# A change to a kernel

A Trainium2 kernel in Tile. Each change is traced through the code before it is run; then its result is given, and at the end why.

## The inputs

From the reference program:

~~~python
D_MODEL = 1024
BATCH = 1
SEQ = 1024
DEPTH = 2
N_A = DEPTH // 2
N_B = DEPTH - N_A
CHUNK = 64
LEFT_CHUNKS = 8
BAND = (LEFT_CHUNKS + 1) * CHUNK
PAD = LEFT_CHUNKS * CHUNK
D_RNN = D_MODEL
LRU_BLOCKS = 8
LRU_BW = D_RNN // LRU_BLOCKS
CONV_W = 4
LRU_C = 8.0
N_HEADS = 16
HEAD_DIM = D_MODEL // N_HEADS
MAX_REL = 2 * CHUNK
MIN_REL = -(CHUNK - 1)
NREL = MAX_REL - MIN_REL + 1
D_FF = 4 * D_MODEL
EPS = 1e-6
kernel_name = 'yoco_rglru_chunk_relbias_hybrid'
_drawn_inputs = setup_inputs
def setup_inputs(seed: int = 0) -> dict:
    key = jax.random.key(seed)
    ks = jax.random.split(key, 24)
    f32 = jnp.float32
    def nrm(k, shape, fan_in):
        return jax.random.normal(k, shape, f32) * (fan_in ** -0.5)
    def gain(k, shape):
        return 1.0 + 0.05 * jax.random.normal(k, shape, f32)
    x = jax.random.normal(ks[0], (BATCH, SEQ, D_MODEL), f32)
    a_norm = gain(ks[1], (N_A, D_MODEL))
    a_w_in = nrm(ks[2], (N_A, D_MODEL, 2 * D_RNN), D_MODEL)
    a_conv_w = nrm(ks[3], (N_A, CONV_W, D_RNN), CONV_W)
    a_conv_b = 0.01 * jax.random.normal(ks[4], (N_A, D_RNN), f32)
    a_w_gate = nrm(ks[5], (N_A, LRU_BLOCKS, LRU_BW, 2 * LRU_BW), LRU_BW)
    a_b_gate = 0.01 * jax.random.normal(ks[6], (N_A, LRU_BLOCKS, 2 * LRU_BW), f32)
    u = jax.random.uniform(ks[7], (N_A, D_RNN), f32, 0.9, 0.999)
    base = u ** (1.0 / LRU_C)
    a_lambda = jnp.log(base) - jnp.log1p(-base)
    a_w_out = nrm(ks[8], (N_A, D_RNN, D_MODEL), D_RNN)
    kv_norm = gain(ks[9], (D_MODEL,))
    w_kv = nrm(ks[10], (D_MODEL, 2 * N_HEADS * HEAD_DIM), D_MODEL)
    k_norm = gain(ks[11], (HEAD_DIM,))
    b_norm = gain(ks[12], (N_B, D_MODEL))
    b_w_q = nrm(ks[13], (N_B, D_MODEL, N_HEADS * HEAD_DIM), D_MODEL)
    b_q_norm = gain(ks[14], (N_B, HEAD_DIM))
    b_rel_bias = 0.1 * jax.random.normal(ks[15], (N_B, N_HEADS, NREL), f32)
    b_w_o = nrm(ks[16], (N_B, N_HEADS * HEAD_DIM, D_MODEL), N_HEADS * HEAD_DIM)
    mlp_norm = gain(ks[17], (DEPTH, D_MODEL))
    w_up = nrm(ks[18], (DEPTH, D_MODEL, D_FF), D_MODEL)
    w_down = nrm(ks[19], (DEPTH, D_FF, D_MODEL), D_FF)
    return {'x': x, 'a_norm': a_norm, 'a_w_in': a_w_in, 'a_conv_w': a_conv_w,
            'a_conv_b': a_conv_b, 'a_w_gate': a_w_gate, 'a_b_gate': a_b_gate,
            'a_lambda': a_lambda, 'a_w_out': a_w_out, 'kv_norm': kv_norm, 'w_kv': w_kv,
            'k_norm': k_norm, 'b_norm': b_norm, 'b_w_q': b_w_q, 'b_q_norm': b_q_norm,
            'b_rel_bias': b_rel_bias, 'b_w_o': b_w_o, 'mlp_norm': mlp_norm,
            'w_up': w_up, 'w_down': w_down}
def setup_inputs(seed=0):
    import zlib
    import numpy as np
    out = dict(_drawn_inputs(seed))
    spreads = {}
    factors = {'a_b_gate': 8.0,
     'kv_norm': 5.237,
     'k_norm': 8.0,
     'b_norm': 8.0,
     'b_q_norm': 8.0,
     'b_rel_bias': 8.0}
    for name, (base, spread) in spreads.items():
        noise = np.random.default_rng([zlib.crc32(name.encode()), seed]).standard_normal(out[name].shape)
        drawn = base * np.exp(spread * noise) if base else spread * noise
        out[name] = __import__('jax').numpy.asarray(drawn.astype(out[name].dtype))
    for name, factor in factors.items():
        out[name] = (out[name] * factor).astype(out[name].dtype)
    return out
~~~

## The kernel

This version passes the check below. Parts that the changes do not touch are left out, as marked.

~~~python
import heapq
import itertools
from contextlib import ExitStack
import concourse.bass as bass
import concourse.tile as tile
from concourse import mybir
from concourse._compat import with_exitstack
from concourse.masks import make_identity
F32 = mybir.dt.float32
F32R = mybir.dt.float32r
AF = mybir.ActivationFunctionType
ALU = mybir.AluOpType
P = 128
T = 1024
D = 1024
NF = 8
H2 = 512
NH = 16
HD = 64
EPS = 1e-6
NG = 66
NS = 10
NRAW = 8
NW = 16
NB = 7
NX = 4
NRAW_A = 3
NW_A = 10
BANKS = {"pj": 2, "tp": 3, "po": 1, "sc": 2}
PIN = 0
WARM = 12
START = 48
SLACK = 14
ROWS = 2
FR = 0.9
LAT = 0.3
C_DMA = 3.8
C_ISSUE = 0.55
C_MOVE = 2.4
DEFER = 3
JP = 2
SC = (2.5, 5.0)
AHEAD = 1
ET = mybir.EngineType
ENG = (ET.PE, ET.Activation, ET.DVE, ET.Pool, ET.SP)
NQ = 16
MASK = 1e30
V_AN, V_CW, V_CB, V_BR, V_BI, V_LAM, V_KVN, V_BN, V_MN = 0, 1, 5, 6, 7, 8, 9, 10, 11
NVEC = 13
def c_act(n):
    return 0.05 + n * 0.0009
def c_dve(n):
    return 0.07 + n * 0.00105
def c_pool(n):
    return 0.02 + n * 0.0012
class Plan:
    def __init__(self, rate=2400):
        self.rate = rate
        self.now = self.t = self.loaded = 0.0
        self.queue, self.count, self.busy = [], 0, {}
    def use(self, engine, cost):
        self.busy[engine] = max(self.busy.get(engine, 0.0), self.t) + cost
        return self.busy[engine] + LAT
    def pe(self, columns):
        self.now = max(self.now, self.t) + columns / self.rate
        return self.now + LAT
    def load(self, words):
        self.loaded = max(self.loaded, self.t + 1.6) + words / 704
        return self.loaded + 1.1
    def start(self, chain, t=None):
        self.count += 1
        heapq.heappush(self.queue, (max(self.t, self.now) if t is None else t, self.count, chain))
    def step(self):
        self.t, _, chain = heapq.heappop(self.queue)
        y = next(chain, None)
        if isinstance(y, float):
            self.start(chain, y)
        elif y is not None:
            y.wait(chain)
    def flush(self):
        while self.queue and self.queue[0][0] <= self.now:
            self.step()
    def idle(self):
        if not self.queue:
            return False
        self.now = max(self.now, self.queue[0][0])
        return True
    def run(self, until=None):
        while self.queue and (until is None or until.at is None):
            self.step()
class Flag:
    def __init__(self, plan):
        self.plan, self.at, self.waiting = plan, None, []
    def is_set(self, t):
        return self.at is not None and self.at <= t
    def set(self, t):
        self.at = t
        for chain in self.waiting:
            self.plan.start(chain, t)
    def wait(self, chain):
        if self.at is None:
            self.waiting.append(chain)
        else:
            self.plan.start(chain, max(self.at, self.plan.t))
class Sema:
    def __init__(self, plan, n):
        self.plan, self.times, self.waiting = plan, [0.0] * n, []
    def free(self, t):
        return bool(self.times) and min(self.times) <= t
    def take(self):
        self.times.remove(min(self.times))
    def release(self, t):
        if self.waiting:
            self.plan.start(self.waiting.pop(0), t)
        else:
            self.times.append(t)
    def wait(self, chain):
        if self.times:
            t = min(self.times)
            self.times.remove(t)
            self.plan.start(chain, max(t, self.plan.t))
        else:
            self.waiting.append(chain)
# ... lines 124 to 140 left out
):
    nc = tc.nc
    act, dve, pool, pe = nc.scalar, nc.vector, nc.gpsimd, nc.tensor
    cp = ctx.enter_context(tc.tile_pool(name="cp", bufs=1))
    tp = ctx.enter_context(tc.tile_pool(name="tp", bufs=12))
    kp = ctx.enter_context(tc.tile_pool(name="kp", bufs=1))
    gp = ctx.enter_context(tc.tile_pool(name="gp", bufs=NG))
    dp = ctx.enter_context(tc.tile_pool(name="dp", bufs=1, space=bass.MemoryType.DRAM))
    first_stage = ExitStack()
    rp = first_stage.enter_context(tc.tile_pool(name="rpa", bufs=NRAW_A))
    wp = first_stage.enter_context(tc.tile_pool(name="wpa", bufs=NW_A))
    bp = first_stage.enter_context(tc.tile_pool(name="bp", bufs=NB))
    pair_stage = ExitStack()
    xp = pair_stage.enter_context(tc.tile_pool(name="xp", bufs=NX, side="right"))
    ps2 = first_stage.enter_context(tc.tile_pool(name="ps2", bufs=4, space=bass.MemoryType.PSUM))
# ... lines 156 to 158 left out
    def nm(s):
        cnt[0] += 1
        return f"{s}_{cnt[0]}"
    def gf(s="g"):
        return gp.tile([P, H2], F32, tag="g", name=nm(s))
    def gr(s="r"):
        return gp.tile([P, H2], F32R, tag="g", name=nm(s))
    def sf(w=H2, s="s"):
        return sp.tile([P, w], F32, tag="s", name=nm(s))
    def bf(s="b", dt=F32):
        return bp.tile([P, T], dt, tag="b", name=nm(s))
    def xf(s="x"):
        return xp.tile([P, T], F32, tag="x", name=nm(s))
    def bank2():
        return ps2.tile([P, T], F32, tag="p", name=nm("p"))
    def rawf():
        return rp.tile([P, H2], F32, tag="raw", name=nm("raw"))
    def wr(s="w"):
        return wp.tile([P, H2], F32R, tag="w", name=nm(s))
    def blocks4(t):
        return t.rearrange("p (k m) -> p k m", k=4)
    def tiny():
        return tp.tile([P, 1], F32, tag="t", name=nm("t"))
    def bank(tag=None):
        if tag is None:
            tag = ("pj", "tp", "sc", "pj", "tp", "sc", "po", "sc")[ring[0] % 8]
            ring[0] += 1
        return ps1.tile([P, H2], F32, tag=tag, name=nm(tag), bufs=BANKS[tag])
    def hs(h):
        return slice(h * H2, (h + 1) * H2)
    early = [PIN]
    def dma(dst, src):
        ins = nc.sync.dma_start(dst, src)
        if early[0]:
            early[0] -= 1
            tc.keep_in_program_order(ins)
    vec = cp.tile([P, NVEC, NF], F32, name="vec")
    hn = cp.tile([P, 2], F32, name="hn")
    onesr = kp.tile([P, P], F32R, name="onesr")
    pool.memset(onesr.bitcast(F32), 1.0)
    ones = onesr.bitcast(F32)
    eps = cp.tile([P, 1], F32, name="eps")
    pool.memset(eps, EPS)
    bdiag = kp.tile([P, P], F32R, name="bdiag")
# ... lines 203 to 205 left out
    ident = kp.tile([P, P], F32, name="ident")
# ... lines 207 to 209 left out
    WOE = dve
# ... lines 211 to 218 left out
    def fetch():
        if fetched[0] == len(wlist):
            return
        src, gain, eng = wlist[fetched[0]]
        fetched[0] += 1
        raws = []
        for x in range(2):
            raw = blocks4(rawf())
            dma(raw, src[:, 4 * x : 4 * x + 4, :])
            raws.append(raw)
        loading.append((raws, gain, eng))
    def prepared():
        raws, gain, eng = loading.pop(0)
        parts = []
        for x, raw in enumerate(raws):
# ... lines 234 to 241 left out
            eng.tensor_tensor(wl, raw, wh.bitcast(F32), ALU.subtract)
            yield ("pool", c_pool(2 * H2)) if eng is pool else ("dve", c_dve(H2))
            parts.append((wh, wl))
        ready.append(parts)
    def prep():
        for _ in prepared():
            pass
    def next_w(late=False):
        while len(ready) < (1 if late else 2) and fetched[0] + len(loading) > 0:
            if not loading:
                if fetched[0] == len(wlist):
                    break
                fetch()
            prep()
        while len(loading) < AHEAD and fetched[0] < len(wlist):
            fetch()
        return ready.pop(0)
    def begin_later():
        wlist[:] = later
        fetched[0] = 0
        fetch()
        prep()
        fetch()
    def wparts(w, k):
        wh, wl = w[k // 4]
        return wh[:, k % 4, :], wl[:, k % 4, :]
    def mm(ps, wp_, xp, start, stop, more=False):
        (wh, wl), (xh, xl) = wp_, xp
        pe.matmul(ps, lhsT=wh, rhs=xh, start=start, stop=False, skip_group_check=more)
        pe.matmul(ps, lhsT=wh, rhs=xl, start=False, stop=False, skip_group_check=more)
        pe.matmul(ps, lhsT=wl, rhs=xh, start=False, stop=stop, skip_group_check=more)
    def mm3(ps, w, xs, half, span=None):
        n = len(xs)
        for k in range(n) if span is None else span:
            mm(ps, wparts(w, k), xs[k][half], k == 0, k == n - 1)
    def split(src, gain=None, where=gr):
        h = where("h")
        l = where("l")
        if gain is None:
            act.activation(h, src, AF.Copy)
            dve.tensor_tensor(l, src, h.bitcast(F32), ALU.subtract)
        else:
            act.activation(h, src, AF.Copy, scale=gain)
            dve.scalar_tensor_tensor(l, src, gain, h.bitcast(F32), ALU.mult, ALU.subtract)
        return h, l
    def lnexp():
        tc.keep_in_program_order(act.preload_act_table_set("natural_log_exp_and_others"))
    def parts(a):
        h = sp.tile([P, H2], F32R, tag="s", name=nm("ah"))
        act.activation(h, a, AF.Copy)
        l = sp.tile([P, H2], F32R, tag="s", name=nm("al"))
        dve.tensor_tensor(l, a, h.bitcast(F32), ALU.subtract)
        return h, l
    def sums(s, a):
        pe.matmul(s, lhsT=onesr, rhs=a[0], start=True, stop=False)
        pe.matmul(s, lhsT=onesr, rhs=a[1], start=False, stop=True)
    def newton(r, ssum, n):
        t = sf()
        act.activation(t, r, AF.Square, scale=(0.5 / n) ** 0.5)
        dve.scalar_tensor_tensor(t, ssum, n * EPS, t, ALU.add, ALU.mult)
        dve.scalar_tensor_tensor(r, t, 1.5, r, ALU.subtract, ALU.mult)
    class Norm:
        def __init__(self):
            self.acc = [None, None]
        def add(self, half, x, eng=dve, sq=None):
            q = gf("acc") if self.acc[half] is None else sf()
            if sq is None:
                act.activation(q, x, AF.Square)
            else:
                sq.tensor_tensor(q, x, x, ALU.mult)
            if self.acc[half] is None:
                self.acc[half] = q
            else:
                eng.tensor_tensor(self.acc[half], self.acc[half], q, ALU.add)
        def rneg(self, half):
            s = bank("tp" if half else "po")
            sums(s, parts(self.acc[half]))
            r = gf("rneg")
            act.activation(r, s, AF.Ln, scale=1.0 / D, bias=eps)
            act.activation(r, r, AF.Exp, scale=-0.5)
            newton(r, s, D)
            return r
    lnexp()
    plan = Plan(2260)
    R = [None, None]
    X = [[None, None] for _ in range(NF)]
    gq = cp.tile([P, 1], F32, name="gq")
    gk = cp.tile([P, 1], F32, name="gk")
    lam = vec[:, V_LAM, :]
    gneg = cp.tile([P, NF], F32, name="gneg")
    sps = cp.tile([P, NF], F32, name="sps")
    sp4 = cp.tile([P, NF], F32, name="sp4")
    sp8 = cp.tile([P, NF], F32, name="sp8")
    e0 = cp.tile([P, NF], F32, name="e0")
    e1 = cp.tile([P, NF], F32, name="e1")
    e2 = cp.tile([P, NF], F32, name="e2")
    def constants():
        def small(f, *args, **kw):
            f(*args, **kw)
            return plan.use("dve", 0.2)
        def aside(f, *args, **kw):
            f(*args, **kw)
            return plan.use("pool", 0.25)
# ... lines 345 to 366 left out
    def a_(n):
        return 0.2 + n * 0.00086
    def d_(n):
        return 0.16 + n * 0.00106
    def p_(n):
        return 0.1 + n * 0.0024
    TABLE = 1.3
    def flags(*shape):
        return {x: Flag(plan) for x in itertools.product(*(range(n) for n in shape))}
# ... lines 376 to 381 left out
    Y = [[None, None] for _ in range(NF)]
# ... lines 383 to 391 left out
    IN_G = (2, 3)
    def load_half(i, y):
        raw = blocks4(rawf())
        dma(raw, wsrc[i][:, 4 * y : 4 * y + 4, :])
        plan.start(split_half(i, y, raw), plan.load(4 * P))
# ... lines 397 to 406 left out
        last = plan.use("dve", d_(H2))
# ... lines 408 to 410 left out
        def token_block(k, h):
            xin[k, h] = gf("x")
            dma(xin[k, h], xT[k, :, hs(h)])
            arrived[k, h].set(plan.load(H2))
# ... lines 415 to 432 left out
    def gate_weights():
        yield arrived[NF - 1, 1]
        for n in range(NF):
# ... lines 436 to 438 left out
            graw = rp.tile([P, 2 * P], F32, tag="graw", name=nm("graw"), bufs=2)
# ... lines 440 to 462 left out
    def rstd(h):
# ... lines 464 to 466 left out
        ss = bank2()[:, hs(h)]
        pe.matmul(ss, lhsT=ones, rhs=xsq[0, h], start=True, stop=True)
        yield plan.pe(5 * H2)
        bs.release(plan.t)
# ... lines 471 to 480 left out
        last = plan.use("dve", d_(H2))
# ... lines 482 to 484 left out
        last = plan.use("dve", d_(H2))
        bs.release(last)
        normal[h,].set(last)
    def part(k, h):
        yield gained[0,]
        yield arrived[k, h]
        x = xin[k, h]
        hi, lo = gr("h"), gr("l")
        g = gneg[:, k : k + 1]
        act.activation(hi, x, AF.Copy, scale=g)
        X[k][h] = (hi, lo)
        yield plan.use("act", a_(H2))
        dve.scalar_tensor_tensor(lo, x, g, hi.bitcast(F32), ALU.mult, ALU.subtract)
        parted[k, h].set(plan.use("dve", d_(H2)))
    def scale(ps):
        yield plan.now + LAT
        for h in range(2):
            yield normal[h,]
            dve.tensor_tensor(ps[:, hs(h)], ps[:, hs(h)], R[h], ALU.mult)
            last = plan.use("dve", d_(H2))
        yield last
# ... lines 506 to 543 left out
        last = plan.use("act", a_(T))
# ... lines 545 to 558 left out
        last = plan.use("dve", 2 * d_(T))
# ... lines 560 to 567 left out
        last = plan.use("pool", p_(T))
# ... lines 569 to 571 left out
        last = plan.use("dve", 2.9)
# ... lines 573 to 581 left out
        last = plan.use("act", a_(T) + TABLE)
# ... lines 583 to 586 left out
        last = plan.use("dve", d_(T))
# ... lines 588 to 595 left out
        last = plan.use("dve", 2 * d_(H2))
# ... lines 597 to 614 left out
    def tensor():
# ... lines 616 to 633 left out
        for kind, n in order:
            if kind == "p":
# ... lines 636 to 639 left out
                for e in range(2):
# ... lines 641 to 643 left out
                    for h in range(2):
                        mm(ps[:, hs(h)], (gw[0][:, e, :], gw[1][:, e, :]), (ch[:, hs(h)], cl[:, hs(h)]), True, True)
                        yield plan.pe(3 * H2) - LAT
                bs.release(plan.now)
# ... lines 648 to 653 left out
            i = widx[n + NF * (kind == "r")]
            yield from block(ps, i, X, allk, True, True)
            plan.start((conv if kind == "r" else gate)(n, ps))
        for _ in range(NG - 4 * NF - 4):
# ... lines 658 to 660 left out
        for j in range(2):
            yield pss
            ahead[j] = bank2()
            yield from block(ahead[j], widx["out", j], Y, range(NF - 2), True, False)
        for j in range(2):
            yield from block(ahead[j], widx["out", j], Y, range(NF - 2, NF - 1), False, False)
        for j in range(NF - 2):
            if j in ahead:
                ps = ahead[j]
                yield from block(ps, widx["out", j], Y, range(NF - 1, NF), False, True)
            else:
                yield pss
                ps = bank2()
                yield from block(ps, widx["out", j], Y, allk, True, True)
            plan.start(o1.result(j, ps))
        last = {}
# ... lines 677 to 742 left out
    FIRST_W = []
    A11, A12, A21, A22 = range(4)
    class Out:
        def __init__(self, resid, mg=None, keep=None):
            self.resid, self.mg, self.keep = resid, mg, keep
            self.norm = Norm()
            self.XR = [[None, None] for _ in range(NF)]
            self.XS = [[None, None] for _ in range(NF)]
            self.XT = [[None] * 4 for _ in range(7)]
            self.rr = [None, None]
        def first(self, ps, j, h, xo=None):
            if xo is None:
                xo = sf()
                dma(xo, self.resid[j, :, hs(h)])
            xt = gf("xr")
            dve.tensor_tensor(xt, ps, xo, ALU.add)
            self.XR[j][h] = xt
        def last(self, j, h):
# ... lines 761 to 765 left out
            dma(self.keep[j, :, hs(h)], xt)
            self.XS[j][h] = True
            if j >= NF - 2:
                return
# ... lines 770 to 796 left out
        def scratch(self):
            return sf()
        def square(self):
            return sf()
        def pair(self):
            return tuple(sp.tile([P, H2], F32R, tag="s", name=nm("a")) for _ in range(2))
        def r(self, h):
            if self.rr[h] is None:
                self.rr[h] = self.norm.rneg(h)
            return self.rr[h]
        def whole(self, Z, j0):
            for j in range(j0, NF - 2):
                w = next_w()
                for h in range(2):
                    ps = bank()
                    mm3(ps, w, Z, h)
                    self.first(ps, j, h)
                    self.last(j, h)
# ... lines 815 to 830 left out
        def __init__(self, resid, mg, keep):
            super().__init__(resid, mg, keep)
            self.came = flags(NF)
            self.made = flags(NF)
            self.first = flags(NF // 2)
            self.xs, self.turn, self.acc = {}, flags(NF + 1), None
            self.turn[0,].set(0.0)
        def scratch(self):
            return gf("sc")
        def square(self):
            return gf("sq")
        def pair(self):
            return gr("ah"), gr("al")
        def loads(self):
            for j in range(NF):
                yield out_y[max(0, NF - 3),] if j < 2 else self.made[j - 2,]
                if j < NF - 2:
                    yield bs
                    self.xs[j] = bf("xr")
                else:
                    yield xs
                    self.xs[j] = xf("xr")
                dma(self.xs[j], self.resid[j])
                self.came[j,].set(plan.load(T))
# ... lines 855 to 935 left out
    def wload(src):
        raw = rawf()
        dma(raw, src)
        return raw
    def wsplit(raw):
        wh, wl = wr("wh"), wr("wl")
        act.activation(wh, raw, AF.Copy)
        dve.tensor_tensor(wl, raw, wh.bitcast(F32), ALU.subtract)
        return blocks4(wh), blocks4(wl)
    def up_weights(layer, q):
        raw = [wload(w_up[layer, q, x]) for x in range(4)]
        return raw, (wsplit(raw[A11]), wsplit(raw[A12])), wsplit(raw[A22])
    def up_sums(raw):
        pool.tensor_tensor(raw[A11], raw[A11], raw[A21], ALU.add)
        pool.tensor_tensor(raw[A21], raw[A21], raw[A22], ALU.add)
        s1 = wsplit(raw[A21])
        pool.tensor_tensor(raw[A22], raw[A22], raw[A11], ALU.add)
        s2 = wsplit(raw[A22])
        pool.tensor_tensor(raw[A12], raw[A12], raw[A22], ALU.add)
        return s1, s2
    def up_first(layer):
        raw = [wload(w_up[layer, 0, x]) for x in range(4)]
        a11, a12 = wsplit(raw[A11]), wsplit(raw[A12])
        pool.tensor_tensor(raw[A11], raw[A11], raw[A21], ALU.add)
        pool.tensor_tensor(raw[A21], raw[A21], raw[A22], ALU.add)
        s1 = wsplit(raw[A21])
        pool.tensor_tensor(raw[A21], raw[A22], raw[A11], ALU.add)
        pool.tensor_tensor(raw[A12], raw[A12], raw[A21], ALU.add)
        return a11, a12, s1, raw[A21], raw[A12], raw[A11], raw[A22]
    def product(o, ps, n, w, start, depth=range(4)):
        for i in depth:
            mm(
                ps, (w[0][:, i, :], w[1][:, i, :]), o.XT[n][i],
                start and i == 0, i == 3, not start and len(depth) == 4,
            )
    class Begin:
# ... lines 972 to 984 left out
        def x(self, j, h):
            return self.o.XR[j][h]
        def act(self, *args, **kw):
            act.activation(*args, **kw)
            return self.plan.use("act", a_(H2))
        def sub(self, out, a, b, op=ALU.subtract):
            dve.tensor_tensor(out, a, b, op)
            return self.plan.use("dve", d_(H2))
        def stt(self, *args):
            dve.scalar_tensor_tensor(*args)
            return self.plan.use("dve", d_(H2))
        def wsplit(self, name, raw, *after):
            for flag in after:
                yield flag
            wh, wl = wr("wh"), wr("wl")
            yield self.act(wh, raw, AF.Copy)
            last = self.sub(wl, raw, wh.bitcast(F32))
            self.w[name] = blocks4(wh), blocks4(wl)
            self.split[name].set(last)
        def parts(self, n, src, gain=None):
            h, l = gr("h"), gr("l")
            if gain is None:
                yield self.act(h, src, AF.Copy)
                last = self.sub(l, src, h.bitcast(F32))
            else:
                yield self.act(h, src, AF.Copy, scale=gain)
                last = self.stt(l, src, gain, h.bitcast(F32), ALU.mult, ALU.subtract)
            self.o.XT[n][3] = h, l
            self.part[n].set(last)
        def plain(self, n, j, *after):
            yield self.came[j]
            for flag in after:
                yield flag
            yield from self.parts(n, self.x(*j), self.g[j[0]])
# ... lines 1019 to 1033 left out
        def sixth(self):
            yield self.part[5]
            yield self.split["s4"]
            yield self.stt(self.b12, self.x(7, 1), self.g[7], self.b12, ALU.mult, ALU.subtract)
            yield from self.parts(6, self.b12)
        def square(self, n, j, h, *after):
            yield self.came[j, h]
            for flag in after:
                yield flag
            q = self.o.square()
            yield self.act(q, self.x(j, h), AF.Square)
            if j == 7:
                yield self.sq[h]
            acc = self.o.norm.acc[h]
            self.sq[n].set(self.sub(acc, acc, q, ALU.add))
        def lows(self, h, *after):
            yield self.sq[2 + h]
            for flag in after:
                yield flag
            acc = self.o.norm.acc[h]
            ah, al = self.o.pair()
            yield self.act(ah, acc, AF.Copy)
            last = self.sub(al, acc, ah.bitcast(F32))
            self.ah[h] = ah, al
            self.low[h].set(last)
        def rneg(self, h):
            yield self.summed[h]
            s = self.ss[h]
            r = gf("rneg")
            yield self.act(r, s, AF.Ln, scale=1.0 / D, bias=eps)
            yield self.act(r, r, AF.Exp, scale=-0.5)
            t = self.o.square()
            yield self.act(t, r, AF.Square, scale=(0.5 / D) ** 0.5)
            yield self.stt(t, s, D * EPS, t, ALU.add, ALU.mult)
            self.stt(r, t, 1.5, r, ALU.subtract, ALU.mult)
            self.o.rr[h] = r
        def outer(self):
            get, c = self.get, self.c
            yield self.step["z0"]
            c["11"] = get()
            yield self.act(c["11"], self.z, AF.Copy)
            self.step["c11"].set(self.plan.t)
            yield self.step["v"]
            self.sub(c["11"], self.v, c["11"], ALU.add)
        def outer2(self):
            get, c = self.get, self.c
            yield self.step["y"]
            c["22"], c["12"] = get(), get()
            yield self.act(c["22"], self.y, AF.Copy)
            yield self.step["z5"]
            last = self.sub(c["12"], self.z, c["22"], ALU.add)
            self.step["c12"].set(last)
            yield self.step["w"]
            self.sub(c["12"], self.p, c["12"], ALU.add)
            yield self.step["z6"]
            self.sub(c["22"], self.z, c["22"], ALU.add)
        def product(self, ps, n, name, start, depth=range(4)):
            w = self.w[name]
            for i in depth:
                mm(
                    ps, (w[0][:, i, :], w[1][:, i, :]), self.o.XT[n][i],
                    start and i == 0, i == 3, not start,
                )
            return self.plan.pe(3 * H2 * len(depth)) - LAT
        def sums(self):
            for h in range(2):
                if self.ss[h] is None and self.low[h].is_set(self.plan.now):
                    self.ss[h] = bank("tp" if h else "po")
                    sums(self.ss[h], self.ah[h])
                    self.summed[h].set(self.plan.pe(2 * H2))
        def tensor(self, ends):
# ... lines 1105 to 1109 left out
            for ps, n, w in ((self.z, 0, "a11"), (self.v, 1, "a12"), (self.y, 4, "s1")):
                yield self.product(ps, n, w, True, early)
            for ps, n, w, done in ((self.z, 0, "a11", "z0"), (self.v, 1, "a12", "v"), (self.y, 4, "s1", "y")):
                yield self.part[n]
                yield self.product(ps, n, w, True, late)
                step[done].set(plan.now + LAT)
            self.sums()
# ... lines 1117 to 1133 left out
        def loads(self):
            yield self.plan.t
            self.raw = [wload(w_up[self.layer, 1, x]) for x in range(4)]
            for x in range(4):
                last = self.plan.load(H2)
            yield last
            yield from self.wsplit("n11", self.raw[A11], self.part[6])
            yield from self.wsplit("n12", self.raw[A12])
            yield from self.wsplit("a22", self.weights[6])
        def prepare(self):
            self.g = {j: vec[:, V_MN + self.o.mg, j : j + 1] for j in (6, 7)}
            for chain in (
                self.plain(0, (6, 0)), self.plain(1, (7, 0)), self.mixed(),
                self.plain(2, (7, 1), self.part[5]), self.sixth(),
                self.square(0, 6, 0, self.part[0]), self.square(1, 6, 1, self.part[4]),
                self.square(2, 7, 0, self.part[4]), self.square(3, 7, 1, self.part[5]),
                self.lows(0), self.lows(1),
            ):
                self.plan.start(chain)
        def start(self, ends=None):
            plan = self.plan
            self.w.update(a11=self.weights[0], a12=self.weights[1], s1=self.weights[2])
            s2, s4, s3 = (self.weights[n] for n in (3, 4, 5))
            chains = [self.tensor(ends), self.outer(), self.outer2(), self.loads(), self.rneg(0), self.rneg(1)]
            for name, raw, after in (("s2", s2, 4), ("s4", s4, 5), ("s3", s3, 2)):
                if raw is None:
                    continue
                chains.append(self.wsplit(name, raw, self.part[after]))
            for chain in chains:
                plan.start(chain, plan.now)
        def result(self):
            c, w = self.c, self.w
            return (self.z, w["a22"], c["11"], c["12"], c["22"]), (self.raw, (w["n11"], w["n12"]))
    def mlp_up(o, layer, begun):
        R = []
        def relu(out, src, h, op):
            dve.scalar_tensor_tensor(out, src, 0.0, R[h], op, ALU.mult)
            act.activation(out, out, AF.Square)
        (z, a22, c11, c12, c22), ahead = begun
        tail = None
        for q in range(NQ + 1):
            if 0 < q < NQ:
# ... lines 1176 to 1180 left out
                z, v = bank("pj"), bank("sc")
                product(o, z, 0, a11, True)
                product(o, v, 1, a12, True)
                c11 = sf()
                act.activation(c11, z, AF.Copy)
# ... lines 1186 to 1191 left out
            if q:
                s1, s2 = up_sums(raw)
                y = bank("tp")
                product(o, y, 4, s1, True)
                product(o, z, 5, s2, False)
                c12, c22 = sf(), sf()
                act.activation(c22, y, AF.Copy)
                dve.tensor_tensor(c12, z, c22, ALU.add)
                s4, s3 = wsplit(raw[A12]), wsplit(raw[A11])
                w = bank("tp")
                product(o, w, 2, s4, True)
                dve.tensor_tensor(c12, w, c12, ALU.add)
                product(o, z, 6, s3, False)
                dve.tensor_tensor(c22, z, c22, ALU.add)
            else:
# ... lines 1207 to 1210 left out
            def tail(q=q, z=z, a22=a22, c11=c11, c12=c12, c22=c22):
                product(o, z, 3, a22, False)
                dma(hid[0, q], c11)
                dma(hid[2, q], c22)
# ... lines 1215 to 1228 left out
    def mlp_down(o, layer, done, ahead=None):
        X = [[gf("x") for _ in range(2)] for _ in range(NF)]
        S = [None] * NQ
        S2 = [None] * NQ
        def block(n, q):
            def load(x):
                return wload(w_down[layer, q, x])
# ... lines 1236 to 1262 left out
        def operand(n, q):
            t = rawf()
            dma(t, hid[n, q])
            return split(t, where=gr if n in (6, 2, 3) else wr)
        def add(banks, j0, h, op):
            for x in range(4):
                xt = X[j0 + x][h]
                dve.tensor_tensor(xt, xt, banks[x], op)
        def finish(j0, h):
            for x in range(4):
                done(j0 + x, h, X[j0 + x][h])
        Z = [bank(tag) for tag in ("pj", "pj", "sc", "sc")]
        left = []
        for n in (0, 1, 5, 4, 6, 2, 3):
            if n in (1, 4):
                Y = [bank(tag) for tag in ("tp", "tp", "tp", "po")]
# ... lines 1279 to 1301 left out
            elif n == 1:
                add(Y, 0, 0, ALU.add)
                left.append((0, 0))
            elif n == 5:
                add(Z, 0, 1, ALU.add)
            elif n == 4:
                add(Y, 4, 1, ALU.subtract)
            elif n == 6:
                add(Z, 4, 1, ALU.subtract)
                left.append((4, 1))
            elif n == 2:
                add(Y, 0, 1, ALU.add)
                left.append((0, 1))
                if ahead is not None:
                    ahead()
            else:
                for x in range(4):
                    xt = X[4 + x][0]
                    dve.tensor_tensor(xt, xt, Z[x], ALU.subtract)
                    done(4 + x, 0, xt)
    x1d = dp.tile([NF, P, T], F32, name="x1d")
    x2d = dp.tile([NF, P, T], F32, name="x2d")
    x3d = dp.tile([NF, P, T], F32, name="x3d")
    od = dp.tile([NF, P, T], F32, name="od")
    hid = dp.tile([7, NQ, P, H2], F32, name="hid")
    o1 = FirstOut(xT, 0, x1d)
    with tc.manual_schedule(engines=set(ENG)):
        idle = bank2()[:, hs(0)]
        wide = onesr.unsqueeze(1).broadcast_to([P, 4, P])
        for x in range(WARM):
            pe.matmul(idle, lhsT=onesr, rhs=wide, start=x == 0, stop=x == WARM - 1)
        plan.start(loads())
        plan.start(gate_weights())
        for h in range(2):
            for k in range(NF):
                plan.start(square(k, h))
            plan.start(rstd(h))
            for k in range(NF):
                plan.start(part(k, h))
        plan.start(tensor())
        begin = Begin(o1, 0, FIRST_W, rawf, plan, {(j, h): o1.made[j,] for j in (6, 7) for h in range(2)})
        begin.prepare()
        plan.start(o1.loads())
        plan.run(o1.made[NF - 1,])
    first_stage.close()
    rp = ctx.enter_context(tc.tile_pool(name="rp", bufs=NRAW, reuse_waits="tile"))
    wp = ctx.enter_context(tc.tile_pool(name="wp", bufs=NW, reuse_waits="tile"))
    ps1 = ctx.enter_context(tc.tile_pool(name="ps1", bufs=1, space=bass.MemoryType.PSUM, reuse_waits="tile"))
    with tc.manual_schedule(engines=set(ENG)):
        begin.start()
        plan.run()
        begun = begin.result()
    pair_stage.close()
    sp = ctx.enter_context(tc.tile_pool(name="sp", bufs=NS, reuse_waits="tile"))
    o2 = Out(None)
    def done1(j, h, x):
        dma(x2d[j, :, hs(h)], x)
        o2.XR[j][h] = x
        o2.last(j, h)
    mlp_up(o1, 0, begun)
    mlp_down(o1, 0, done1, begin_later)
    X, R = o2.XS, o2.rr
    EV, OD = slice(0, 64), slice(64, 128)
    SIDES = ((EV, OD), (OD, EV))
    SLE = pool
    REL = pool
    KEYS, QUERIES, VALUES = range(3)
    plan = Plan()
    tps = Sema(plan, BANKS["tp"])
    scs = Sema(plan, BANKS["sc"])
    pos = Sema(plan, BANKS["po"])
    rows = Sema(plan, ROWS)
    def move(dst, src):
        dma(dst, src)
        return plan.use("sp", C_ISSUE) + C_MOVE
    class Proj:
        def __init__(self, t):
            self.t = t
            self.Q = [[None, None], [None, None]]
            self.K = [[None, None], [None, None]]
            self.KL = [[None, None], [None, None]]
            self.VS = [None, None]
            self.made = {(kind, h): Flag(plan) for kind in range(3) for h in range(2)}
        def values(self, h, ps):
            yield scaled[h]
            q = gf("q")
            dve.scalar_tensor_tensor(q, ps, -1.0, R[h], ALU.mult, ALU.mult)
            yield plan.use("dve", c_dve(H2))
            yield tps
            pt = bank("tp")
            for b in range(4):
                pe.transpose(pt[:, b * P : (b + 1) * P], q[:, b * P : (b + 1) * P], ident)
            yield plan.pe(8 * P)
            pv = pt.rearrange("p (b f) -> p b f", b=4)
            vs = []
            for e in range(2):
                st = gr("vs").rearrange("p (b f) -> p b f", b=4)
                hi, lo = st[:, :, e * 64 : e * 64 + 64], st[:, :, 64 - e * 64 : 128 - e * 64]
                src = pv[:, :, e * 64 : e * 64 + 64]
                act.activation(hi, src, AF.Copy)
                yield plan.use("act", c_act(256))
                dve.tensor_tensor(lo, src, hi.bitcast(F32), ALU.subtract)
                last = plan.use("dve", c_dve(256))
                vs.append(st)
            tps.release(last)
            self.VS[h] = vs
            self.made[VALUES, h].set(last)
        def normed(self, kind, h, ps):
            keys = kind == KEYS
            yield scaled[h]
            q = gf("q")
            dve.scalar_tensor_tensor(q, ps, -1.0, R[h], ALU.mult, ALU.mult)
            yield plan.use("dve", c_dve(H2))
            sh = gr("sh")
            act.activation(sh, q, AF.Square)
            plan.use("act", c_act(H2))
            s = sf()
            pool.tensor_tensor(s, q, q, ALU.mult)
            yield plan.use("pool", c_pool(2 * H2))
            sl = gr("sl")
            SLE.tensor_tensor(sl, s, sh.bitcast(F32), ALU.subtract)
            yield plan.use("pool", c_pool(2 * H2)) if SLE is pool else plan.use("dve", c_dve(H2))
            yield tps
            ss = bank("tp")
            pe.matmul(ss, lhsT=bdiag, rhs=sh, start=True, stop=False)
            pe.matmul(ss, lhsT=bdiag, rhs=sl, start=False, stop=True)
            yield plan.pe(2 * H2)
            r = gf("hr")
            act.activation(r, ss, AF.Ln, scale=1.0 / HD, bias=eps)
            yield plan.use("act", c_act(H2))
            act.activation(r, r, AF.Exp, scale=-0.5)
            yield plan.use("act", c_act(H2))
            x = sf()
            act.activation(x, r, AF.Square, scale=(0.5 / HD) ** 0.5)
            yield plan.use("act", c_act(H2))
            dve.scalar_tensor_tensor(x, ss, HD * EPS, x, ALU.add, ALU.mult)
            last = plan.use("dve", c_dve(H2))
            tps.release(last)
            yield last
            dve.scalar_tensor_tensor(r, x, 1.5, r, ALU.subtract, ALU.mult)
            yield plan.use("dve", c_dve(H2))
            dve.scalar_tensor_tensor(q, q, gk if keys else gq, r, ALU.mult, ALU.mult)
            yield plan.use("dve", c_dve(H2))
            even, odd, low = gr("ev"), gr("od"), gr("lo")
            act.activation(even, q, AF.Copy)
            yield plan.use("act", c_act(H2))
            dve.tensor_tensor(low, q, even.bitcast(F32), ALU.subtract)
            yield plan.use("dve", c_dve(H2))
            ev, od, lo = (x.bitcast(F32) for x in (even, odd, low))
            last = move(od[OD], ev[OD])
# ... lines 1452 to 1465 left out
        def steps(self):
            for kind in (KEYS, QUERIES, VALUES):
                w = yield from weight()
                for h in range(2):
                    ps = bank("pj")
                    for k in range(NF):
                        mm3(ps, w, X, h, (k,))
                        plan.pe(3 * H2)
                        if k == NF - 1:
                            plan.start(self.values(h, ps) if kind == VALUES else self.normed(kind, h, ps))
                        yield None
    def prepare():
        last = None
        for engine, cost in prepared():
            last = plan.use(engine, cost)
            yield last
        coming.pop(0).set(last)
        fetch()
    def scale(h, delay):
        yield delay
        a = parts(o2.norm.acc[h])
        yield plan.use("dve", c_dve(H2)) + c_act(H2)
        yield tps
        ss = bank("tp")
# ... lines 1490 to 1497 left out
        plan.use("act", c_act(H2))
        last = plan.use("dve", 2 * c_dve(H2)) + c_act(H2) + LAT
        tps.release(last)
        scaled[h].set(last)
    scaled = [Flag(plan), Flag(plan)]
    coming = []
    def weight():
        if not ready:
            yield coming[0]
        w = ready.pop(0)
        if loading:
            coming.append(Flag(plan))
            plan.start(prepare())
        return w
    def load_bias(hd):
        b = biases[hd] = sf(640)
        dma(b, relb[hd])
        yield plan.t + C_DMA
        pool.tensor_scalar(b, b, -1.0, 1.0, ALU.mult, ALU.mult)
        pool.memset(b[0:64, 576:640], MASK)
        pool.memset(b[64:128, 0:64], MASK)
        biased[hd].set(plan.use("pool", 1.0))
    class Unit:
        def __init__(self, t, e, h, u):
            self.t, self.e, self.h, self.u = t, e, h, u
            self.i0 = i0 = 4 * h + 2 * u
            full = list(range(max(0, i0 - 3), i0 + 1))
            self.jobs = [[(kb, qi) for kb in full[g : g + 2] for qi in range(2)] for g in range(0, len(full), 2)]
            self.jobs.append([(i0 + 1, 1)] + ([(i0 - 4, 0)] if i0 >= 4 else []))
            self.probs = [None, None]
            self.prev, self.weighed = None, Flag(plan)
            self.parts = [None] * len(self.jobs)
            self.scored = [Flag(plan), Flag(plan)]
            self.spread = [Flag(plan) for _ in self.jobs]
        def run(self):
            pr = projs[self.t]
            yield pr.made[QUERIES, self.h]
            yield pr.made[KEYS, self.h]
            yield biased[2 * self.t + self.e]
            for qi in range(2):
                plan.start(self.score(qi))
            yield self.scored[0]
            yield self.scored[1]
            for x in range(len(self.jobs)):
                yield tps
                plan.start(self.turned(x, self.transpose(x)))
                yield plan.pe(2 * P * len(self.jobs[x]))
            rows.release(plan.t)
            if self.prev is not None:
                yield self.prev.weighed
            yield pr.made[VALUES, self.h]
            if self.u == 0:
                yield pos
                room["po"] = bank("po")
            po = room["po"]
            for x in range(len(self.jobs)):
                yield self.spread[x]
                self.weigh(x, po)
                yield plan.pe(4 * P * len(self.jobs[x]) // (1 if x == len(self.jobs) - 1 else 2))
            self.weighed.set(plan.t)
            if self.u == 1:
                yield from self.leave(po)
        def score(self, qi):
            e, i = self.e, self.i0 + qi
            pr, bias = projs[self.t], biases[2 * self.t + self.e]
            h = i // 4
            k0 = max(0, i - 4) * P
            k1 = (i + 1) * P
            wdt = k1 - k0
            sc = sf(640, "sc")
            mx = 3e38
            qc = slice((i % 4) * P, (i % 4 + 1) * P)
            for kh in range(2):
                a, b = max(k0, kh * H2), min(k1, (kh + 1) * H2)
                if a >= b:
                    continue
                yield scs
                ps = bank("sc")
                kc = slice(a - kh * H2, b - kh * H2)
                pe.matmul(ps[:, kc], lhsT=pr.Q[e][h][:, qc], rhs=pr.K[e][kh][:, kc], start=True, stop=False)
                pe.matmul(ps[:, kc], lhsT=pr.Q[e][h][:, qc], rhs=pr.KL[e][kh][:, kc], start=False, stop=True)
                yield plan.pe(2 * (b - a))
                m = tiny()
                dve.tensor_tensor_reduce(
                    sc[:, a - k0 : b - k0], ps[:, kc], bias[:, 640 - k1 + a : 640 - k1 + b],
                    scale=1.0, scalar=mx, op0=ALU.add, op1=ALU.min, accum_out=m,
                )
                last = plan.use("dve", c_dve(b - a))
                scs.release(last)
                mx = m
            yield last
            sm = tiny()
            act.activation(sc[:, :wdt], sc[:, :wdt], AF.Exp, scale=-1.0, bias=mx, accum_out=sm)
            yield plan.use("act", c_act(wdt) + 0.2)
            dve.reciprocal(sm, sm)
            yield plan.use("dve", 0.08)
            pool.tensor_scalar(sc[:, :wdt], sc[:, :wdt], sm, 1.0, ALU.mult, ALU.mult)
            self.probs[qi] = (k0 // P, sc)
            self.scored[qi].set(plan.use("pool", c_pool(wdt)))
        def transpose(self, x):
            pt = bank("tp")
            for g, (kb, qi) in enumerate(self.jobs[x]):
                kb0, sc = self.probs[qi]
                pe.transpose(pt[:, g * P : (g + 1) * P], sc[:, (kb - kb0) * P : (kb - kb0 + 1) * P], ident)
            return pt
        def turned(self, x, pt):
            job = self.jobs[x]
            n = len(job) * P
            yield plan.t + n / 1200
            ph, pl = gr("ph"), gr("pl")
            act.activation(ph[:, :n], pt[:, :n], AF.Copy)
            yield plan.use("act", c_act(n))
            dve.tensor_tensor(pl[:, :n], pt[:, :n], ph[:, :n].bitcast(F32), ALU.subtract)
            last = plan.use("dve", c_dve(n))
            tps.release(last)
            c = self.u * 256
            if x == len(self.jobs) - 1:
                part = [(kb, ph, pl, g * P, P, c + qi * P) for g, (kb, qi) in enumerate(job)]
            else:
                part = [(job[g][0], ph, pl, g * P, 256, c) for g in range(0, len(job), 2)]
            self.parts[x] = part
            self.spread[x].set(last)
        def weigh(self, x, po):
            vs = projs[self.t].VS
            final = len(self.parts[x]) - 1 if x == len(self.jobs) - 1 else None
            for y, (kb, ph, pl, off, wid, col) in enumerate(self.parts[x]):
                st = vs[kb // 4][self.e][:, kb % 4, :]
                out = po[:, col : col + wid]
                pe.matmul(out, lhsT=st, rhs=ph[:, off : off + wid], start=x == 0 and y == 0, stop=False)
                pe.matmul(out, lhsT=st, rhs=pl[:, off : off + wid], start=False, stop=y == final)
        def leave(self, po):
            t, e, h = self.t, self.e, self.h
            mine, other = SIDES[e]
            if e == 0:
                room[h] = gf("o")
            o = room[h]
            tmp = sf()
            act.activation(tmp[mine], po[other], AF.Copy)
            yield plan.use("act", c_act(H2))
            dve.tensor_tensor(o[mine], po[mine], tmp[mine], ALU.add)
            last = plan.use("dve", c_dve(H2))
            pos.release(last)
            yield last
            if e == 1:
                if t < NF - 2:
                    dma(od[t, :, hs(h)], o)
                else:
                    yield from self.halves(t, h, o, dve)
        def halves(self, k, h, o, eng):
            hi, lo = gr("h"), gr("l")
            act.activation(hi, o, AF.Copy)
            yield plan.use("act", c_act(H2))
            eng.tensor_tensor(lo, o, hi.bitcast(F32), ALU.subtract)
            OS[k][h] = (hi, lo)
            split_o[k, h].set(plan.use("pool", c_pool(2 * H2)) if eng is pool else plan.use("dve", c_dve(H2)))
        def reload(self, k, h):
            ot = sf()
            dma(ot, od[k, :, hs(h)])
            yield plan.t + C_DMA
            yield from self.halves(k, h, ot, REL)
    o3 = Out(x2d, 1, x3d)
    OS = [[None, None] for _ in range(NF)]
    split_o = {(k, h): Flag(plan) for k in range(NF) for h in range(2)}
    projs = []
    room = {}
    biases = {}
# ... lines 1664 to 1667 left out
    def wo_steps():
        for j0 in range(0, JP, 2):
# ... lines 1670 to 1674 left out
            for h in range(2):
                for j, w in zip(js, ws):
                    ps = bank("pj")
                    for k in range(NF - 1):
# ... lines 1679 to 1683 left out
                        if k == NF - 2:
                            o3.first(ps, j, h)
                            plan.use("dve", c_dve(H2))
                        yield None
    def filling():
        for t in range(NF):
            projs.append(Proj(t))
            n = 0
            for y in projs[t].steps():
                if y is None:
                    n += 1
                    if t == NF - 1 and 0 <= n - 5 * NF - 2 < NF - 2:
                        plan.start(units[0].reload(n - 5 * NF - 2, 0))
                yield y
        yield from wo_steps()
# ... lines 1699 to 1706 left out
    with tc.manual_schedule(engines=set(ENG)) if ENG else ExitStack():
        plan.start(load_bias(0))
        for h in range(2):
            plan.start(scale(h, SC[h]))
        while True:
            plan.flush()
            if begun < len(units) and filled >= due[begun] and rows.free(plan.now):
# ... lines 1714 to 1720 left out
            if fill is not None and (begun == len(units) or filled < due[begun] + SLACK):
                if blocked is None or blocked.is_set(plan.now):
                    blocked = next(fill, True)
                    if blocked is None:
                        filled += 1
                    elif blocked is True:
                        fill = blocked = None
                    continue
# ... lines 1729 to 1731 left out
    for j in range(JP):
        for h in range(2):
            ps = bank()
            mm(ps, wparts(wl7, j), OS[NF - 1][h], True, True)
            xt = o3.XR[j][h]
            dve.tensor_tensor(xt, ps, xt, ALU.add)
# ... lines 1738 to 1741 left out
    with tc.manual_schedule(engines=set(ENG)):
        plan = Plan(2260)
        came = {(j, h): Flag(plan) for j in range(NF - 2, NF) for h in range(2)}
        begin = Begin(o3, 1, weights, sf, plan, came)
# ... lines 1746 to 1749 left out
    def done2(j, h, x):
        dma(outT[j, :, hs(h)], x)
    mlp_up(o3, 1, begun)
    mlp_down(o3, 1, done2)
_NAMES = [
# ... lines 1755 to 1759 left out
    def blocks(w):
        nb = w.shape[1] // P
        return w.reshape(NF, P, nb, P).transpose(2, 1, 0, 3)
# ... lines 1763 to 1782 left out
def kernel(**inputs):
    import numpy as np
    import concourse.bacc as bacc
    from concourse.bass_utils import run_bass_kernel_spmd
    nc = bacc.Bacc("TRN2", target_bir_lowering=False, num_devices=1)
    lay = _layout(inputs)
    arrays, args = {}, []
    for name in _NAMES:
        a = lay[name]
        arrays[f"in_{name}"] = a
        args.append(
            nc.dram_tensor(f"in_{name}", a.shape, mybir.dt.from_np(a.dtype), kind="ExternalInput").ap()
        )
    args.append(nc.dram_tensor("out_0", (NF, P, T), F32, kind="ExternalOutput").ap())
# ... lines 1797 to 1802 left out
~~~

## The check

Each version is built for the chip and then run in the instruction-level simulator with its race detector on. The run must end, and the outputs must be finite and agree with the reference within bounds. A version can fail by a data race, a semaphore race, a deadlock, NaN or inf, wrong values, a read of memory that it has not written, or a refusal by the build. The simulator fills memory that was never written with NaN and refuses most reads of bytes that still belong to an earlier tile. Tile gives a tile its slot at its first write; tiles of one tag take their slots in the order in which the code first writes them, while other ready work may be reordered; a deadlock over slots is found when the kernel is built.

## Change 1, to the kernel above

~~~diff
--- before.py
+++ after.py
@@ -1574,7 +1574,8 @@
                 yield scs
                 ps = bank("sc")
                 kc = slice(a - kh * H2, b - kh * H2)
-                pe.matmul(ps[:, kc], lhsT=pr.Q[e][h][:, qc], rhs=pr.K[e][kh][:, kc], start=True, stop=False)
+                pe.matmul(ps[:, kc], lhsT=pr.Q[e][h][0:64, qc], rhs=pr.K[e][kh][0:64, kc], start=True, stop=False)
+                pe.matmul(ps[:, kc], lhsT=pr.Q[e][h][64:128, qc], rhs=pr.K[e][kh][64:128, kc], start=False, stop=False)
                 pe.matmul(ps[:, kc], lhsT=pr.Q[e][h][:, qc], rhs=pr.KL[e][kh][:, kc], start=False, stop=True)
                 yield plan.pe(2 * (b - a))
                 m = tiny()
~~~

### Trace

1. The diff has one hunk, in `Unit.score`. The matmul of `pr.Q[e][h][:, qc]` by `pr.K[e][kh][:, kc]` (128 contraction rows, `start=True`) becomes two: rows `0:64` with `start=True, stop=False`, then rows `64:128` with `start=False, stop=False`. Both write `ps[:, kc]`, a slice of one PSUM bank of tag `sc` (`BANKS["sc"]` is 2). The third matmul, by `pr.KL[e][kh]` over all 128 rows with `stop=True`, is unchanged. No tag, pool or plan charge changes.

2. Shapes. For i = 0: `k0 = 0`, `k1 = 128`, only kh = 0 runs, a = 0, b = 128. For i = 3: k0 = 0, k1 = 512, one trip with 512 columns. For i = 4: k0 = 0, k1 = 640, so kh = 0 covers 0 to 512 and kh = 1 covers 512 to 640. For i = 7: k0 = 384, k1 = 1024, so kh = 0 takes columns 384 to 512 and kh = 1 takes 0 to 512 of its bank. `qc` is always 128 columns. Each lhsT is [64, 128], each rhs is [64, n], and the output is [128, n] with n at most 512. The contraction dimensions match, and the output fits one 2 KiB bank.

3. Are the halves legal operands? They start at partitions 0 and 64, both permitted row-tile starts, and lhsT and rhs of each instruction start on the same partition. Dtypes are unchanged. On the printed rules, nothing refuses them.

4. Are the bytes written? The lines that place `Q`, `K` and `KL` after `last = move(od[OD], ev[OD])` are left out. The removed matmul read all 128 rows of the same Q and K columns, after `yield pr.made[QUERIES, self.h]` and `yield pr.made[KEYS, self.h]`. The two new reads together cover exactly those rows, so they name no new byte.

5. Does the arithmetic hold? A sum over 128 rows equals rows 0 to 63 plus rows 64 to 127. The first matmul clears the bits and overwrites; the second has no start and adds to the same columns; the third adds the low part and closes the group. In program order this gives the old score, save for rounding.

6. Do the two new matmuls overlap on the array? The first uses array rows 0 to 63 and the second 64 to 127: different row groups, hence different row tiles. No instruction lies between them, since there is no `yield` there. In the Trainium skill's TensorE page, tiles in distinct row groups run concurrently, with starts about 4 ns apart, while a 512-column matmul streams for over 200 ns. So both are in flight for nearly their whole length.

7. Where do both write? Each writes `ps[:, kc]`: the same bank, all four quadrants, the very same columns. The Trainium skill's PSUM page says that different row tiles may not access one PSUM bank at the same time, that software must keep them apart, and that doing so raises a collision at 4 or more columns. Here n is at least 128.

8. Does anything order the pair? Both are issued by `pe`, so they have only queue order. Tile gives two TensorE instructions in one bank nothing more than that, and its stated exception is precisely two writes from different row tiles into one bank. The remedy of separate PSUM tiles is absent: both name the one `ps`. The PE completes matmuls in program order, but this does not prevent the simultaneous writes of two concurrent streams. `tc.manual_schedule` and the plan's times add no wait between them either; `yield plan.pe(2 * (b - a))` follows all three. The question stays open and becomes the finding.

9. The neighbours. The third matmul uses all 128 rows, so it shares row groups with both halves and cannot run beside them as a separate row tile. The preceding full-height matmuls have the same property. The conflict therefore lies between the two halves.

10. Scheduling. `plan.pe(2 * (b - a))` now understates the PE work, but the plan's flags only order emission; data dependencies on `ps` into `dve.tensor_tensor_reduce` remain tracked through `ps` and `m`. `scs.release(last)` still follows that reader. No new slot is taken, so no cycle over slots arises.

11. Weighing. Space, operands, written bytes and arithmetic close. The pair of row tiles on one bank does not, and it occurs on the first trip of the first unit, on every schedule, since the two are adjacent. The forecast is a PSUM bank conflict reported by the race detector. The remaining doubt is whether the detector models concurrency between row tiles; if it did not, the sums would come out right.

Verdict before the run: it fails with a data race (chance of passing: 24 in 100).

### Result

The version failed with a data race.

~~~text
PsumBankConflict: PSUM bank conflict (core 0): PE WRITE(sc_1790_8494) and the earlier PE WRITE(sc_1790_8494) both use PSUM bank 5, partitions 0-31, and nothing orders them: the earlier instruction is PE instruction #4146 and engine PE is only synchronized with PE instructions through #4114. PSUM collision: two Tensor Engine matmuls from different row tiles (stationary operands at SBUF partitions 0 and 64, tiling mode 64x128) write the same PSUM bank quadrant (partitions 0-127 and 0-127) without ordering. The PE array runs different row tiles of one tiling mode concurrently; on trn2 this is NRT error 1004 (PSUM_COLLISION) at 4 or more fp32 columns per matmul and silently wrong sums at 1-2 columns.
Prior Instruction I-8495 :  PE Matmult out=[dt.float32@sc_1790_8494_set:[[512, 128], [1, 128]]] in=[dt.float32r@ev_1743_8302_set:[[512, 64], [1, 128]], dt.float32r@ev_1763_8382_set:[[512, 64], [1, 128]]] start_tensor_calc=True stop_tensor_calc=False tile_size=(64, 128) tile_position=(0, 0)  update:S[PE_49]+=4
Current Instruction I-8496 :  PE Matmult wait:S[DMAHW3_49]>=1120 out=[dt.float32@sc_1790_8494_set:[[512, 128], [1, 128]]] in=[dt.float32r@ev_1743_8302_set+32768:[[512, 64], [1, 128]], dt.float32r@ev_1763_8382_set+32768:[[512, 64], [1, 128]]] start_tensor_calc=False stop_tensor_calc=False tile_size=(64, 128) tile_position=(64, 0)  update:S[PE_49]++1
~~~

## Trying a fix

Steps 6 to 8 found this: I-8495 (#4146, tile_position (0, 0)) and I-8496 ((64, 0)) write `sc_1790_8494`, bank 5, with PE synchronized only through #4114. The upper half needs its own bank; `sc` has two, so one permit must cover both.

~~~diff
--- before.py
+++ after.py
@@ -1369,5 +1369,5 @@
     plan = Plan()
     tps = Sema(plan, BANKS["tp"])
-    scs = Sema(plan, BANKS["sc"])
+    scs = Sema(plan, BANKS["sc"] // 2)
     pos = Sema(plan, BANKS["po"])
     rows = Sema(plan, ROWS)
@@ -1573,16 +1573,19 @@
                     continue
                 yield scs
-                ps = bank("sc")
+                ps, px = bank("sc"), bank("sc")
                 kc = slice(a - kh * H2, b - kh * H2)
                 pe.matmul(ps[:, kc], lhsT=pr.Q[e][h][0:64, qc], rhs=pr.K[e][kh][0:64, kc], start=True, stop=False)
-                pe.matmul(ps[:, kc], lhsT=pr.Q[e][h][64:128, qc], rhs=pr.K[e][kh][64:128, kc], start=False, stop=False)
+                pe.matmul(px[:, kc], lhsT=pr.Q[e][h][64:128, qc], rhs=pr.K[e][kh][64:128, kc], start=True, stop=True)
                 pe.matmul(ps[:, kc], lhsT=pr.Q[e][h][:, qc], rhs=pr.KL[e][kh][:, kc], start=False, stop=True)
                 yield plan.pe(2 * (b - a))
                 m = tiny()
+                dve.tensor_tensor(
+                    sc[:, a - k0 : b - k0], px[:, kc], bias[:, 640 - k1 + a : 640 - k1 + b], ALU.add
+                )
                 dve.tensor_tensor_reduce(
-                    sc[:, a - k0 : b - k0], ps[:, kc], bias[:, 640 - k1 + a : 640 - k1 + b],
+                    sc[:, a - k0 : b - k0], ps[:, kc], sc[:, a - k0 : b - k0],
                     scale=1.0, scalar=mx, op0=ALU.add, op1=ALU.min, accum_out=m,
                 )
-                last = plan.use("dve", c_dve(b - a))
+                last = plan.use("dve", 2 * c_dve(b - a))
                 scs.release(last)
                 mx = m
~~~

The halves now write separate live tiles; the full-height matmul joins the half starting at partition 0. Two vector adds, each with one PSUM input, rebuild the score, and bank reuse waits on them. One permit for two banks prevents two chains from holding one each. PSUM stays at eight banks. Remaining risks are the in-place reduce and the changed emission order, which could upset tag `s` slots or left-out scheduling lines; a pass is likely. Chance of passing: 82 in 100.

The patched version passed the check.

The run confirms that the halves pass when they write separate tiles, with no new deadlock or value error; the patched version was not run on a chip. The patch cures the fault and keeps the split. It gives up the second `sc` bank as room for another score chain and adds a vector pass per trip. The try's reason for the single permit was off. No `yield` stands between the two `bank("sc")` calls and the matmuls, and tiles of one tag are first written in code order, so two chains could not each hold one bank and wait for the other's. The permit keeps a second chain from taking banks before the first chain's vector reads are emitted. The permit and charge hunks are not proven alone. The printed lines show no other such split.

## Why change 1 failed

The rule that decides the case stands in the Trainium skill's PSUM page and in the message: different row tiles of one tiling mode may not write one bank and quadrant unordered, and PE queue order is not enough. Before the change, a single matmul over all 128 rows protected these lines, since it left no second row tile.

On a chip the pair is at risk. The skill measured the collision error at 4 or more fp32 columns for two such TensorE writes, and here there are at least 128. The collision needs real overlap in time, and for this particular pair a DMA wait may delay the second matmul; this kernel was not run on a chip.

The trace in hindsight. The forecast was right, by the right cause. Steps 6 to 8 decided it, and the patched version bears out the row-tile conflict that they name. Step 6 overstates: "both are in flight for nearly their whole length" is not established, because I-8496 carries a DMA wait, so its start may lag. Step 11's "on every schedule" holds for the missing ordering, not for the overlap in time. Step 9 rested on inference for the full-height neighbours; the message names only the two halves. The result settles step 11's doubt: the checker does model row-tile concurrency. The patched version's pass showed no second fault.

To carry over. When a matmul is split along its contraction rows into parts of one tiling mode starting at different partitions, check whether the parts write one PSUM bank and quadrant, in the same columns or not, with no wait or explicit drain that orders them: they are different row tiles, and PE queue order does not keep their writes apart.
